# A change to a kernel

A Trainium2 kernel in Tile for eight cores. Each change is traced through the code before it is run; then its result is given, and at the end why.

## The inputs

From the reference program:

~~~python
D_MODEL = 2048
BATCH = 1
SEQ = 256
DEPTH = 1
CTX_LEN = 256
GRID_W = 64
Q_BLOCK = 128
ROPE_THETA = 10000.0
EPS = 1e-6
ADA_CHUNKS = 6
A_HEADS = 16
A_KV_HEADS = 4
A_HEAD_DIM = 128
B_HEADS = 8
B_HEAD_DIM = 64
B_V_DIM = 2 * B_HEAD_DIM
A_Q = A_HEADS * A_HEAD_DIM
A_KV = A_KV_HEADS * A_HEAD_DIM
B_QK = B_HEADS * 2 * B_HEAD_DIM
B_V = B_HEADS * B_V_DIM
KV_WIDTH = 2 * A_KV + B_QK + B_V
IN_WIDTH = KV_WIDTH + A_Q + B_QK + 2 * D_MODEL
D_FF = -(-8 * D_MODEL // (3 * 256)) * 256
kernel_name = "hybrid_gqa_diffattn_prefix_dit_block"
_drawn_inputs = setup_float32
def setup_float32(seed: int = 0) -> dict:
    key = jax.random.key(0)
    ks = jax.random.split(key, 24)
    f32 = jnp.float32
    L = DEPTH
    def w(k, shape, fan_in, s=1.0):
        return jax.random.normal(k, shape, f32) * (s * fan_in ** -0.5)
    def gain(k, shape):
        return 1.0 + 0.05 * jax.random.normal(k, shape, f32)
    return {
        'x': jax.random.normal(ks[0], (BATCH, SEQ, D_MODEL), f32),
        'c': jax.random.normal(ks[1], (BATCH, D_MODEL), f32),
        'ctx': jax.random.normal(ks[2], (BATCH, CTX_LEN, D_MODEL), f32),
        'c_ctx': jax.random.normal(ks[3], (D_MODEL,), f32),
        'w_ada': w(ks[4], (L, D_MODEL, ADA_CHUNKS * D_MODEL), D_MODEL, 0.5),
        'b_ada': 0.02 * jax.random.normal(ks[5], (L, ADA_CHUNKS * D_MODEL), f32),
        'norm1_g': gain(ks[6], (L, D_MODEL)),
        'w_in': w(ks[7], (L, D_MODEL, IN_WIDTH), D_MODEL),
        'q_norm_a': gain(ks[8], (L, A_HEAD_DIM)),
        'k_norm_a': gain(ks[9], (L, A_HEAD_DIM)),
        'q_norm_b': gain(ks[10], (L, B_HEAD_DIM)),
        'k_norm_b': gain(ks[11], (L, B_HEAD_DIM)),
        'lam_q1': 0.1 * jax.random.normal(ks[12], (L, B_HEAD_DIM), f32),
        'lam_k1': 0.1 * jax.random.normal(ks[13], (L, B_HEAD_DIM), f32),
        'lam_q2': 0.1 * jax.random.normal(ks[14], (L, B_HEAD_DIM), f32),
        'lam_k2': 0.1 * jax.random.normal(ks[15], (L, B_HEAD_DIM), f32),
        'subln_g': gain(ks[16], (L, B_V_DIM)),
        'w_br_a': w(ks[17], (L, A_Q, D_MODEL), A_Q),
        'w_br_b': w(ks[18], (L, B_V, D_MODEL), B_V),
        'w_out': w(ks[19], (L, D_MODEL, D_MODEL), D_MODEL),
        'norm2_g': gain(ks[20], (L, D_MODEL)),
        'w_ff_gate': w(ks[21], (L, D_MODEL, D_FF), D_MODEL),
        'w_ff_up': w(ks[22], (L, D_MODEL, D_FF), D_MODEL),
        'w_ff_down': w(ks[23], (L, D_FF, D_MODEL), D_FF),
    }
def setup_float32(seed=0):
    import zlib
    import numpy as np
    out = dict(_drawn_inputs(seed))
    spreads = {}
    factors = {'norm1_g': 8.0,
     'q_norm_a': 8.0,
     'k_norm_a': 8.0,
     'q_norm_b': 8.0,
     'k_norm_b': 8.0,
     'lam_q1': 8.0,
     'lam_k1': 4.166,
     'lam_q2': 64.0,
     'lam_k2': 8.0,
     'subln_g': 7.505,
     'norm2_g': 3.681}
    for name, (base, spread) in spreads.items():
        noise = np.random.default_rng([zlib.crc32(name.encode()), seed]).standard_normal(out[name].shape)
        drawn = base * np.exp(spread * noise) if base else spread * noise
        out[name] = __import__('jax').numpy.asarray(drawn.astype(out[name].dtype))
    for name, factor in factors.items():
        out[name] = (out[name] * factor).astype(out[name].dtype)
    return out
def setup_inputs():
    return {k: jnp.asarray(v).astype(jnp.bfloat16) for k, v in setup_float32(0).items()}
~~~

## The kernel

This version passes the check below. Parts that the changes do not touch are left out, as marked.

~~~python
import math
import numpy as np
import ml_dtypes
import concourse.bass as bass
from concourse.libnrt import PhysicalAddress, get_dma_mask_from_physical, logical_to_physical_core_id
from concourse import mybir
BF = mybir.dt.bfloat16
F32 = mybir.dt.float32
F16 = mybir.dt.float16
AF = mybir.ActivationFunctionType
ALU = mybir.AluOpType
AX = mybir.AxisListType
# ... lines 13 to 26 left out
def _rope_tables():
    def ang(hd):
        nf = hd // 4
        freqs = (10000.0 ** (-np.arange(nf, dtype=np.float32) / nf)).astype(np.float32)
        row = np.repeat(np.arange(4, dtype=np.float32), 64)
# ... lines 32 to 36 left out
def kernel(tc, ins, outs):
    nc = tc.nc
    V, A, P, T, S = nc.vector, nc.scalar, nc.gpsimd, nc.tensor, nc.sync
    SYNC = mybir.DependencyInfo(mybir.DependencyClass.Sync, mybir.DependencyReason.DATA)
    NOSYNC = mybir.DependencyInfo(mybir.DependencyClass.NoSync, mybir.DependencyReason.DATA)
    hist, limit, ordered = [], [LIMIT], []
    def wd(dst, src):
        d = S.dma_start(out=dst, in_=src)
        if len(hist) >= 8:
            tc.add_manual_dep(d.ins, hist[-limit[0]].ins.name, SYNC, reason="bound the loads in flight")
        if ordered:
            tc.add_manual_dep(d.ins, hist[-1].ins.name, NOSYNC, reason="the loads keep their order")
        hist.append(d)
# ... lines 50 to 52 left out
    own_d = nc.inline_tensor(np.repeat(np.eye(8, dtype=np.float32)[:, None, :], 128, axis=1), "own_const")
    rope_d = nc.inline_tensor(_rope_tables(), "rope_const")
    with tc.sbuf_pool(name="cst", bufs=1) as cst, \
# ... lines 56 to 73 left out
        bufA = cst.tile([128, 4144], BF, name="bufA")
# ... lines 75 to 79 left out
        cg = bufA[:, 0:4096].bitcast(F16).rearrange("p (r k n) -> p r k n", r=8, k=16)
        xg = bufB[:].rearrange("p j r n -> p (j r n)").bitcast(F16).rearrange("p (r k n) -> p r k n", r=8, k=16)
        kvg = bufB[:].rearrange("p j r n -> p (j r n)").bitcast(F16).rearrange("p (r n) -> p r n", r=8)
        with tc.collective(replica_groups=GROUPS, shared_outs=[g1[:], gg[:], bufA[:], bufB[:], bufO[:]], sems=16) as cc:
            sem = list(cc.sems)
            def send(dst, src, pat="R p f -> S p R f", form="repeat", s=None):
                s = sem.pop(0) if s is None else s
                inc = cc.remote_dma_broadcast_einops(dst, src, remote_sem=s, **{form: pat})
                return lambda **k: cc.wait_inc(s, inc, acquire=[dst], **k)
            def bcast(*a, block=False, **k):
                send(*a, **k)(block_collective=block)
# ... lines 91 to 124 left out
            pid = S.partition_id()
            S.dma_start(out=xc[:, 0, :], in_=ins["x"][0, bass.ds(pid * 32, 32), :].rearrange("n (q d) -> (n q) d", q=4))
            bav = ins["b_ada"][0].rearrange("(c r j q) -> c r j q", c=6, r=8, j=2)
            wada = ins["w_ada"][0].rearrange("(k p) c -> p k c", p=128)
# ... lines 129 to 134 left out
            for j in range(2):
                S.dma_start(out=sv[50 + 6 * j:56 + 6 * j, :], in_=bav[:, bass.ds(pid, 1), j, :].rearrange("c r q -> (c r) q"))
            S.dma_start(out=sv[48:50, :], in_=ins["norm2_g"][0].rearrange("(r j q) -> r j q", r=8, j=2)[bass.ds(pid, 1), :, :].rearrange("r j q -> (r j) q"))
            wa[1] = load_ada(1)
            m1_done = []
            def ada_mv(w, ch, out2):
                for j in range(2):
# ... lines 142 to 145 left out
                    m1_done.append(e_)
            win = ins["w_in"][0].rearrange("(k p) c -> p k c", p=128)
# ... lines 148 to 157 left out
            def load_wi(segs, dst, width, parts, kk):
                ds = []
                for k0, n in parts:
                    w = slot()[:, 0:n * width].rearrange("p (k c) -> p k c", k=n)
                    for a in range(0, n, kk):
                        m = min(kk, n - a)
                        for o, w_, base, kind in segs:
                            ds.append(wd(w[:, a:a + m, o:o + w_], win[:, k0 + a:k0 + a + m, bass.ds(coff(base, kind), w_)]))
                    for k in range(n):
                        dst[k0 + k] = w[:, k, :]
                return ds
            EN = mybir.EngineType
            with tc.manual_schedule(engines={EN.PE, EN.DVE, EN.Activation, EN.Pool, EN.SP}):
# ... lines 171 to 175 left out
                A.dma_start(out=sv[0:16, :], in_=ins["c"][0].rearrange("(k p) -> k p", p=128))
                A.dma_start(out=sv[16:32, :], in_=ins["c_ctx"][:].rearrange("(k p) -> k p", p=128))
                A.dma_start(out=ident[:], in_=ident_d[:])
                A.dma_start(out=xc[:, 1, :], in_=ins["ctx"][0].rearrange("n (q d) -> (n q) d", q=4))
                A.activation(th[:, 0:1], mhalf[:, 0:1], AF.Tanh)
                P.dma_start(out=grp[:], in_=grp_d[:])
                P.dma_start(out=sv[32:48, :], in_=ins["norm1_g"][0].rearrange("(k p) -> k p", p=128))
                for nm, o, w_ in (('q_norm_a', 0, 128), ('k_norm_a', 128, 128), ('q_norm_b', 256, 64), ('k_norm_b', 320, 64), ('subln_g', 768, 128), ('lam_q1', 512, 64), ('lam_k1', 576, 64)):
                    P.dma_start(out=gv[:, o:o + w_], in_=ins[nm][:, :])
# ... lines 185 to 204 left out
                for i in range(2):
# ... lines 206 to 209 left out
                    if i == 0:
                        s0 = sem.pop(0)
                        inc0 = cc.remote_dma_broadcast_einops(xg.rearrange("p r k n -> p r (k n)"), xst[:, 0, :, :].rearrange("p k n -> p (k n)"),
                                                              remote_sem=s0, repeat="R p f -> S p R f")
                        for nm, o, w_ in (('lam_q2', 640, 64), ('lam_k2', 704, 64), ('k_norm_b', 384, 64)):
                            P.dma_start(out=gv[:, o:o + w_], in_=ins[nm][:, :])
# ... lines 216 to 220 left out
                inc0 += cc.remote_dma_broadcast_einops(g1[:].rearrange("p r a b c -> p r (a b c)"), m1[:].rearrange("p a b c -> p (a b c)"),
                                                       remote_sem=s0, repeat="R p f -> S p R f")
# ... lines 223 to 230 left out
                for d in dA[:4]:
                    tc.add_manual_dep(d.ins, m1_done[-1].ins.name, SYNC, reason="the first exchanges go ahead of the loads")
                cc.wait_inc(s0, inc0, acquire=[g1[:], bufB[:]])
# ... lines 234 to 248 left out
                tc.add_manual_dep(cc.last_trigger.ins, dA[2].ins.name, SYNC, reason="the first loads go ahead of the exchange of ctx")
                for d in mods:
                    tc.add_manual_dep(cc.last_trigger.ins, d.ins.name, SYNC, reason="the buffer of x is free when ctx has come")
# ... lines 252 to 257 left out
            S.dma_start(out=own[:], in_=own_d[:].rearrange("a p r -> p a r")[:, bass.ds(pid, 1), :].rearrange("p a r -> p (a r)"))
            wd(xo[:], ins["x"][0].rearrange("(t p) c -> p t c", p=128)[:, :, bass.ds(pid * 256, 256)])
# ... lines 260 to 264 left out
            wba = wload(ins["w_br_a"], 16, 4)
            wbb = wload(ins["w_br_b"], 8, 4)
# ... lines 267 to 270 left out
            ordered.append(1)
            wot = wload(ins["w_out"], 16, 2)
# ... lines 273 to 290 left out
                    mid()
                P.tensor_tensor(out=rr[:, 0:n], in0=ms[:, 0:n], in1=mhalf[:, 0:n], op=ALU.pow)
                return rr
            ad = cst.tile([128, 4, 2, 2], F32, name="ad")
            gm = cst.tile([128, 2], F32, name="gm")
            A2 = cst.tile([128, 2], F32, name="A2")
            xso0 = cst.tile([128, 256], BF, name="xso0")
            xso1 = cst.tile([128, 262], BF, name="xso1")
            xso = [xso0[:].rearrange("p (j c) -> p j c", j=2), xso1[:, 0:258].rearrange("p (j c) -> p j c", j=2)]
            xoT = cst.tile([128, 2, 256], BF, name="xoT")
            pB, pCB, mas = [], [], []
            bA = bufA[:, 0:4096].rearrange("p (t r h n) -> p t r h n", t=2, r=8, h=2)
            def steps():
                for l_ in (pB, pCB):
                    for _ in range(2):
                        l_.append(bankp("pb"))
                for k in range(16):
                    for rt in range(2):
                        T.matmul(pB[rt][:, 0:384], hT[:, k, 128 * rt:128 * rt + 128], wB[k][:, 0:384], start=(k == 0), stop=(k == 15))
                        yield 0.197
                for c in range(2):
                    for k in range(16):
                        for rt in range(2):
                            T.matmul(pCB[c][:, 128 * rt:128 * rt + 128], hcT[:, k, 128 * rt:128 * rt + 128], wB[k][:, 128 * c:128 * c + 128],
                                     start=(k == 0 and rt == 0), stop=(k == 15 and rt == 1))
                            yield 0.066
                for t in range(2):
                    for ab in range(2):
                        pg = bank("pg")
                        for j in range(2):
                            for k in range(16):
                                T.matmul(pg[:, 128 * j:128 * j + 128], wgt[ab][:, k, 128 * j:128 * j + 128], hT[:, k, 128 * t:128 * t + 128], start=(k == 0), stop=(k == 15))
                                if (j, k) != (1, 15):
                                    yield 0.066
                        A.activation(tg[:, ab, :, 128 * t:128 * t + 128], pg[:, 0:256].rearrange("p (j n) -> p j n", j=2), AF.Tanh, scale=0.5)
                        yield 0.066
                    yield from amerge(t)
            def amerge(t):
                pba = bank("pba")
                for j in range(2):
                    for r in range(8):
                        for hd in range(2):
                            T.matmul(pba[:, 128 * j:128 * j + 128], wba[:, 2 * r + hd, 128 * j:128 * j + 128], bA[:, t, r, hd, :],
                                     start=(r == 0 and hd == 0), stop=(r == 7 and hd == 1))
                            if (j, r, hd) != (1, 7, 1):
                                yield 0.066
                ma = f_tile(256, "ma")
                V.scalar_tensor_tensor(out=ma.rearrange("p (j n) -> p j n", j=2), in0=tg[:, 0, :, 128 * t:128 * t + 128], scalar=1.0,
                                       in1=pba[:, 0:256].rearrange("p (j n) -> p j n", j=2), op0=ALU.add, op1=ALU.mult)
                mas.append(ma)
                yield 0.066
            def x_cols():
                pxo = bankb("pxo")
                for j in range(2):
                    for t in range(2):
                        T.transpose(pxo[:, 256 * j + 128 * t:256 * j + 128 * t + 128], xo[:, t, 128 * j:128 * j + 128], ident[:])
                A.copy(xoT[:].rearrange("p a b -> p (a b)"), pxo[:, 0:512])
            onesh = cst.tile([128, 1], F16, name="onesh")
            scf = cst.tile([128, 16], F32, name="scf")
            gfin = gq[:].bitcast(F16).rearrange("p (a n) -> p a n", a=3)
            gfin4 = scr[:].rearrange("p t n -> p (t n)")[:, 0:384].bitcast(F16).rearrange("p (a n) -> p a n", a=3)
            def mv_acc(w, ks, acc, gfin=gfin, end=16):
                vks, pks = [k for k in range(end) if k % 3 != 1], range(1, end, 3)
                for k in ks:
                    if k % 3 == 1:
                        gt = acc[1] if k == 1 else sq2[:, k // 3 % 2, :]
                        A.activation(gt, w[:, k, :], AF.Copy, scale=scf[:, k:k + 1])
                        if k > 1:
                            P.tensor_tensor(out=gfin[:, 1, :] if k == pks[-1] else acc[1], in0=acc[1], in1=gt, op=ALU.add)
                        continue
                    a = 2 * ((k - (k + 1) // 3) % 2)
                    if k in (0, 2):
                        V.tensor_scalar(out=acc[a], in0=w[:, k, :], scalar1=scf[:, k:k + 1], scalar2=None, op0=ALU.mult)
                    else:
                        V.scalar_tensor_tensor(out=gfin[:, a, :] if k in vks[-2:] else acc[a], in0=w[:, k, :], scalar=scf[:, k:k + 1], in1=acc[a], op0=ALU.mult, op1=ALU.add)
            def mv_sum(gfin=gfin, w=None, ks=()):
                pm = bank("pm")
                for j in range(2):
                    for k in ks:
                        T.matmul(pm[:, j:j + 1], w[:, k, 128 * j:128 * j + 128], sc[:, k, 0:1], start=(k == ks[0]), stop=False)
# ... lines 371 to 376 stand in the diff
                        T.matmul(pm[:, 2 * j:2 * j + 2], wa[ch][:, k, 128 * j:128 * j + 128], sc[:, k, :], start=(k == 0 and j == 0), stop=(k == 15 and j == 1))
                if half == 0:
# ... lines 379 to 385 stand in the diff
                c_ = next(G, 9.0)
                done[0] += 1
                return c_
            def fill(us):
                while us > 0:
                    us -= step()
            def fill_to(n):
                while done[0] < n and step() < 9:
                    pass
            class Attn:
                def __init__(self, insts, vidx, bf, bb):
                    self.bf, self.bb = bf, bb
                    self.insts, self.vidx = insts, vidx
                    self.ps, self.nb, self.pr, self.sm, self.rc, self.st = [], [], [], [], {}, {}
                    self.pt, self.po = {}, {}
                def score(self):
                    for qt, inst in self.insts:
                        ps = self.bf("sc")
                        T.matmul(ps[:], qT[:, inst, 128 * qt:128 * qt + 128], kT[:, inst // 2, :], start=True, stop=True)
                        self.ps.append(ps)
                def soft(self, i):
                    nm = tmp.tile([128, 1], F32, tag="nm", bufs=8, name="nm")
                    V.tensor_reduce(out=nm[:], in_=self.ps[i][:], axis=AX.X, op=ALU.max, negate=True)
                    pr = tmp.tile([128, 512], BF, tag="pr", bufs=4, name="pr")
                    sm = tmp.tile([128, 1], F32, tag="sm", bufs=8, name="sm")
                    A.activation(pr[:], self.ps[i][:], AF.Exp, bias=nm[:], accum_out=sm[:])
                    self.pr.append(pr)
                    self.sm.append(sm)
                def recip(self, i):
                    rc = tmp.tile([128, 1], F32, tag="rc", bufs=8, name="rc")
                    V.reciprocal(rc[:], self.sm[i][:])
                    self.rc[i] = rc
                def trans(self, i):
                    self.pt[i] = self.bb("pT")
                    for m in range(4):
                        T.transpose(self.pt[i][:, m * 128:m * 128 + 128], self.pr[i][:, 128 * m:128 * m + 128], ident[:])
                def copy(self, i, eng):
                    st = tmp.tile([128, 512], BF, tag="st", bufs=4, name="st")
                    (V.tensor_copy if eng is V else A.copy)(st[:], self.pt[i][:, 0:512])
                    self.st[i] = st
                def out(self, i):
                    self.po[i] = self.bf("po")
                    for m in range(4):
                        T.matmul(self.po[i][:, 0:128], self.st[i][:, m * 128:m * 128 + 128], vv[:, m, self.vidx, :], start=(m == 0), stop=(m == 3))
            with tc.manual_schedule(engines={EN.PE, EN.DVE, EN.Activation, EN.Pool}):
                pA = [bank("pa") for _ in range(2)]
                pCA = [bank("pca") for _ in range(2)]
                def proj_A(k0, lat):
                    h_, pb, c0 = (hT, pA, 0) if lat else (hcT, pCA, 256)
                    for k in range(k0, k0 + 4):
                        for rt in range(2):
                            T.matmul(pb[rt][:, 0:384 - c0], h_[:, k, 128 * rt:128 * rt + 128], wA[k][:, c0:384], start=(k == 0), stop=(k == 15))
                proj_A(0, 1)
                pgv = [bankp("pgv") for _ in range(2)]
                T.matmul(pgv[0][:, 0:384], onesb[:], gv[:, 0:384], start=True, stop=True)
                T.matmul(pgv[1][:, 0:384], onesb[:], gv[:, 512:896], start=True, stop=True)
                for o, w_, s_ in ((0, 128, 128 ** -0.5), (128, 128, 1.0), (256, 64, 64 ** -0.5), (320, 64, 1.0)):
                    V.tensor_scalar(out=gq[:, o:o + w_], in0=pgv[0][:, o:o + w_], scalar1=s_, scalar2=None, op0=ALU.mult)
                A.activation(sg[:], pgv[1][:, 256:384], AF.Copy, scale=0.8)
                T.matmul(pgv[1][:, 384:385], gv[:, 128:256], onesb[:, 0:1], start=True, stop=True)
                T.matmul(pgv[1][:, 385:386], gv[:, 320:448], onesb[:, 0:1], start=True, stop=True)
                TB = cst.tile([128, 2, 2, 2, 64], F32, name="TB")
                wait_c()
                modulate(hcT, cg, 1)
                def tables(tb, half, base, segs, rts=(0, 1)):
                    for rt in rts:
                        cosv, sinv = rope[:, rt, base:base + half], rope[:, rt, base + half:base + 2 * half]
                        for i, o in segs:
                            g_ = gq[:, o:o + 2 * half]
                            V.tensor_tensor(out=tb[:, rt, 0, i, :].rearrange("p (h d) -> p h d", h=2), in0=cosv.unsqueeze(1).to_broadcast([128, 2, half]),
                                            in1=g_.rearrange("p (h d) -> p h d", h=2), op=ALU.mult)
                            V.scalar_tensor_tensor(out=tb[:, rt, 1, i, 0:half], in0=sinv, scalar=-1.0, in1=g_[:, half:2 * half], op0=ALU.mult, op1=ALU.mult)
                            V.tensor_tensor(out=tb[:, rt, 1, i, half:2 * half], in0=sinv, in1=g_[:, 0:half], op=ALU.mult)
                tables(TA, 64, 0, ((0, 0), (1, 128)))
                P.memset(onesh[:], 1.0)
                P.tensor_copy(scf[:], sc[:, :, 0])
                for rt in range(2):
                    cosv, sinv, nsin = rope[:, rt, 128:160], rope[:, rt, 160:192], rope[:, rt, 192:224]
                    for i, o in ((0, 320), (1, 256)):
                        g_ = gq[:, o:o + 64]
# ... lines 466 to 483 left out
                for k0, lat in ((0, 0), (4, 0), (8, 1), (8, 0), (12, 1), (12, 0)):
                    proj_A(k0, lat)
                s_kv = sem.pop(0)
                told = cc.remote_sem_update_broadcast(s_kv, release=[bufA[:, 0:4096]]).ins.remote_sem_inc()
# ... lines 488 to 493 left out
                for arm in tc.SwitchCoreId([EN.Pool], n=128):
                    for lg in (arm.logical ^ 1, arm.logical):
                        to = PhysicalAddress.from_phys(logical_to_physical_core_id(lg, arm.node_id_4, trn_type="TRN2"))
                        mask = get_dma_mask_from_physical(arm.pa.phys, to.phys)
                        cc.remote_dma(kvg[:, arm.logical % 2, :], kvf, remote_sem=s_kv, pid=to.pnc, routing_id=to.rid, dma_engine_mask=mask)
                wait_kv = lambda: cc.wait_inc(s_kv, told + 2 * bin(mask).count("1"), acquire=[kvg[:, 0:2, :]])
# ... lines 500 to 558 left out
                sA, incA = sem.pop(0), []
                def heads(qt, f, mid=None):
                    poa = bankb("poa")
                    oas = []
                    for hd in range(2):
# ... lines 564 to 568 left out
                        oas.append(oa)
# ... lines 570 to 575 left out
                    incA.append(cc.remote_dma_broadcast_einops(bufA[:, 2048 * qt:2048 * qt + 2048].rearrange("p (r b) -> p r b", r=8), oT[:, qt, :],
                                                               remote_sem=sA, repeat="R p f -> S p R f"))
# ... lines 578 to 584 left out
                def squares_B():
                    for rt in range(2):
                        x4.append(pB[rt][:, 0:384].rearrange("p (u s d) -> p u s d", u=3, s=2)[:, 0:3:2, :, :])
# ... lines 588 to 595 left out
                def rows_B(rt):
# ... lines 597 to 603 left out
                    xks.append((t1, t2))
# ... lines 605 to 668 left out
                cc.wait_inc(sA, sum(incA), acquire=[bufA[:, 0:4096]], block_collective=False)
# ... lines 670 to 687 left out
                sB, incB = sem.pop(0), []
# ... lines 689 to 704 left out
                def send_B(g, o1, ro, f):
# ... lines 706 to 711 left out
                    for d in held if g else ():
                        tc.add_manual_dep(d.ins, c_.ins.name, SYNC, reason="the exchange of the heads goes ahead of the loads")
                    incB.append(cc.remote_dma_broadcast_einops(bufO[:, :, 128 * g:128 * g + 128], oT[:, 2, 128 * g:128 * g + 128], remote_sem=sB, repeat="R p f -> S p R f"))
# ... lines 715 to 736 left out
                B.recip(3)
                d0 = diff_r(*d0)
                fill(0.85)
                B.out(2)
                B.out(3)
                d1 = diff_r(*diff(1))
                send_B(0, *d0, 1.5)
                send_B(1, *d1, 0.9)
                cc.wait_inc(sB, sum(incB), acquire=[bufO[:]], block_collective=False)
                TAf = TA[:].rearrange("p a b c d -> p (a b c d)")
                acc2 = [TAf[:, 256 * a:256 * a + 256] for a in range(3)]
                acc4 = [ksq[:, 0:256], ksq[:, 256:512], TAf[:, 768:1024]]
                mv_acc(wa[2], range(11), acc2)
                fill_to(192)
                mv_acc(wa[2], range(11, 16), acc2)
                fill(2.9)
                mg = cst.tile([128, 2, 2, 128], BF, name="mg")
                xn_ = cst.tile([128, 2, 2, 128], BF, name="xnew")
                bB = bufB[:].rearrange("p t r (j n) -> p t r j n", j=2)
                bx = [bufA[:, 0:2048].rearrange("p (r j c) -> p r j c", r=8, j=2), bufA[:, 2048:4144].rearrange("p (r c) -> p r c", r=8)[:, :, 0:258].rearrange("p r (j c) -> p r j c", j=2)]
                sent4 = []
                def merge(t):
                    pbb = [bankp("pbb")] * 2 if t == 0 else [bankp("pbb") for _ in range(2)]
                    mb = f_tile(256, "mb")
                    s_, inc = sem.pop(0), 0
                    for j in range(2):
                        for r in range(8):
                            T.matmul(pbb[j][:, 128 * j:128 * j + 128], wbb[:, r, 128 * j:128 * j + 128], bufO[:, r, 128 * t:128 * t + 128], start=(r == 0), stop=(r == 7))
                        if t == 0 and j == 0:
                            continue
                        js = slice(j if t else 0, j + 1)
                        ns = slice(128 * js.start, 128 * js.stop)
                        V.scalar_tensor_tensor(out=mb[:, ns].rearrange("p (j n) -> p j n", n=128), in0=tg[:, 1, js, 128 * t:128 * t + 128], scalar=1.0,
                                               in1=pbb[j][:, ns].rearrange("p (j n) -> p j n", n=128), op0=ALU.add, op1=ALU.mult)
                        sent4.append(V.tensor_tensor(out=mg[:, t, js, :].rearrange("p j n -> p (j n)"), in0=mas[t][:, ns], in1=mb[:, ns], op=ALU.add))
                        inc += cc.remote_dma_broadcast_einops(bufB[:, t, :, ns], mg[:, t, js, :].rearrange("p j n -> p (j n)"), remote_sem=s_, repeat="R p f -> S p R f")
                    cc.wait_inc(s_, inc, acquire=[bufB[:, t, :, :]], block_collective=False)
                sent5, sqs = [], []
                xA = sq2[:].rearrange("p a n -> p (a n)")[:, 0:256].rearrange("p (j n) -> p j n", j=2)
                def out_proj(t):
                    pw = [bankp("pw") for _ in range(2)]
                    xs = xso[t]
                    if t == 0:
                        s_, inc = sem.pop(0), 0
                        for j in range(2):
                            A.activation(xA[:, j, :], xoT[:, j, 0:128], AF.Copy, scale=A2[:, j:j + 1])
                    def resid(j):
                        V.scalar_tensor_tensor(out=xn_[:, t, j, :], in0=pw[j][:, 0:128], scalar=gm[:, j:j + 1], in1=xoT[:, j, 128 * t:128 * t + 128],
                                               op0=ALU.mult, op1=ALU.add)
                    for j in range(2):
                        for jj in range(2):
                            for r in range(8):
                                T.matmul(pw[j][:, 0:128], wot[:, 2 * r + jj, 128 * j:128 * j + 128], bB[:, t, r, jj, :],
                                         start=(jj == 0 and r == 0), stop=(jj == 1 and r == 7))
                        if t == 0:
                            sent5.append(V.scalar_tensor_tensor(out=xs[:, j, 0:128], in0=pw[j][:, 0:128], scalar=gA[:, j:j + 1], in1=xA[:, j, :], op0=ALU.mult, op1=ALU.add))
                            inc += cc.remote_dma_broadcast_einops(bx[0][:, :, j, :], xs[:, j, 0:128], remote_sem=s_, repeat="R p f -> S p R f")
                        else:
                            resid(j)
                            (A.activation(xs[:, j, 0:128], xn_[:, t, j, :], AF.Copy, scale=A2[:, j:j + 1]) if j == 0 else
                             V.tensor_scalar(out=xs[:, j, 0:128], in0=xn_[:, t, j, :], scalar1=A2[:, j:j + 1], scalar2=None, op0=ALU.mult))
                    if t == 0:
                        cc.wait_inc(s_, inc, acquire=[bx[0]], block_collective=False)
                        for j in range(2):
                            resid(j)
                    sqs.append(A.activation(sqb[:, :, 128 * t:128 * t + 128], xn_[:, t, :, :], AF.Square, scale=2048 ** -0.5))
                merge(0)
                mv_acc(wa[4], range(11), acc4, gfin4, 11)
                fill_to(10000)
                merge(1)
                pm = mv_sum()
                V.tensor_tensor(out=ad[:, 0, :, 0], in0=pm[:, 0:2], in1=svT[:, 52:59:6], op=ALU.add)
                V.tensor_scalar(out=gm[:], in0=ad[:, 0, :, 0], scalar1=0.5, scalar2=None, op0=ALU.mult)
                pm = mv_sum(gfin4, wa[4], range(11, 16))
                V.tensor_tensor(out=ad[:, 2, :, 0], in0=pm[:, 0:2], in1=svT[:, 54:61:6], op=ALU.add)
                V.scalar_tensor_tensor(out=A2[:], in0=ad[:, 2, :, 0], scalar=1.0, in1=svT[:, 48:50], op0=ALU.add, op1=ALU.mult)
                gA = cst.tile([128, 2], F32, name="gA")
                V.tensor_tensor(out=gA[:], in0=gm[:], in1=A2[:], op=ALU.mult)
                out_proj(0)
                pm3 = bank("pm")
# ... lines 817 to 822 stand in the diff
            rB = cst.tile([128, 256], F32, name="rB")
            rBc = []
            e5 = bufA[:, 2048:4144].rearrange("p (r c) -> p r c", r=8)
            def row_sums():
                pss = bank("pss")
                for t in range(2):
# ... lines 829 to 835 stand in the diff
                rs2 = cst.tile([128, 2], F32, name="rs2")
                P.tensor_tensor(out=rs2[:], in0=ss2[:], in1=mhalf[:, 0:2], op=ALU.pow)
                return rs2
            def make_rB(rs2):
                prs = bank("prs")
                for t in range(2):
                    V.tensor_scalar(out=drs[:, 0, t, :], in0=ident[:], scalar1=rs2[:, t:t + 1], scalar2=None, op0=ALU.mult)
                    V.scalar_tensor_tensor(out=drs[:, 1, t, :], in0=ident[:], scalar=rs2[:, t:t + 1], in1=drs[:, 0, t, :], op0=ALU.mult, op1=ALU.subtract)
                for i in range(2):
                    T.matmul(prs[:, 0:256], onesk[:], drs[:, i, :, :].rearrange("p t n -> p (t n)"), start=(i == 0), stop=(i == 1))
                rBc.append(V.tensor_copy(rB[:], prs[:, 0:256]))
            fg = ins["w_ff_gate"][0].rearrange("(k p) c -> p k c", p=128)
            fu = ins["w_ff_up"][0].rearrange("(k p) c -> p k c", p=128)
            wg = {}
            lasts = []
            def load_ff(c0, nc_, per):
                for k0 in range(0, 16, per):
                    n = min(per, 16 - k0)
                    w = slot()[:, 0:2 * nc_ * n].rearrange("p (k g c) -> p k g c", k=n, g=2)
                    for k in range(n):
                        wg[c0, k0 + k] = w[:, k, :, :]
                    if c0:
                        lasts.append((k0, n, w))
                    for a, m in ((0, 4), (4, 2), (6, 2)) if c0 == 0 and k0 else [(a, 2) for a in range(0, n, 2)]:
                        for gu, f_ in enumerate((fg, fu)):
                            yield wd(w[:, a:a + m, gu, :], f_[:, k0 + a:k0 + a + m, c0:c0 + nc_])
            lds = []
            for d in load_ff(0, 256, 8):
                lds.append(d)
                if len(lds) == 8:
                    limit[0] += 2
            limit[0] = LIMIT + 1
            c1 = load_ff(256, 448, 4)
            for d in lds[4:]:
                tc.add_manual_dep(d.ins, sent4[2].ins.name, SYNC, reason="the exchange of the merged rows goes ahead of the loads")
            lds = lds[6:]
# ... lines 872 to 879 stand in the diff
            def ff_w(f, gu, k):
                if f == 5:
                    return wl[:, k, :, :].rearrange("p a b -> p (a b)")
                return wg[0, k][:, gu, 128 * f:128 * f + 128] if f < 2 else wg[256, k][:, gu, 128 * f - 256:128 * f - 128]
            V.memset(act[64:128, 5, :], 0.0)
            def ff_one(pb, f, gu, t, k, start, stop):
# ... lines 886 to 892 stand in the diff
                                ff_one(pg[f][gu], f, gu, 0, k, k == 0, False)
                    if (0, k0) in hooks:
# ... lines 895 to 908 stand in the diff
            def ff_mid():
                pg = {f: [bank("pgu") for _ in range(2)] for f in (2, 3)}
                cut = 12
                for k in range(cut):
                    for f in pg:
                        for gu, pb in enumerate(pg[f]):
                            for t in range(2):
                                ff_one(pb, f, gu, t, k, k == 0 and t == 0, False)
                pg4.extend(bankp("pgu") for _ in range(2))
                for gu, pb in enumerate(pg4):
                    for k in range(4):
                        for t in range(2):
                            ff_one(pb, 4, gu, t, k, k == 0 and t == 0, False)
                for f in pg:
                    for gu, pb in enumerate(pg[f]):
                        for k in range(cut, 16):
                            for t in range(2):
                                ff_one(pb, f, gu, t, k, False, k == 15 and t == 1)
                return pg
            def ff_last(f):
                pg = {f: pg4 if f < 5 else [bankp("pgu")]}
                k0 = 4 if f < 5 else 0
                for gu, pb in enumerate(pg[f]):
                    for t in range(2):
                        for k in range(k0, 16):
                            ff_one(pb, f, gu, t, k, k == 0 and t == 0, k == 15 and t == 1)
                return pg
            def ff_ev(pg):
                for f, pb in pg.items():
                    n = 128 if f < 5 else 64
                    pgt = pb[0][0:n]
                    pup = pb[1] if f < 5 else pb[0][64:128]
                    rb = rB[:] if f < 5 else rB[64:128]
                    bs = tmp.tile([128, 2], F32, tag="bs", bufs=4, name="bs")
                    V.tensor_copy(bs[0:n, 0:1], pgt[:, 256:257])
                    bg, bu = bs[0:n, 0:1], bs[0:n, 1:2]
                    ta = f_tile(256, "ta")
                    tu = f_tile(256, "tu")
                    V.tensor_tensor(out=ta[0:n], in0=pgt[:, 0:256], in1=rB[0:n], op=ALU.mult)
                    V.tensor_copy(bs[0:n, 1:2], pup[:, 256:257])
                    V.tensor_tensor(out=tu[0:n], in0=pup[:, 0:256], in1=rb, op=ALU.mult)
                    sl = f_tile(256, "sl")
                    A.activation(sl[0:n], ta[0:n], AF.Silu, bias=bg)
                    ev = V.scalar_tensor_tensor(out=act[0:n, f, :], in0=tu[0:n], scalar=bu, in1=sl[0:n], op0=ALU.add, op1=ALU.mult)
                    evs.append(ev)
            evs = []
            rs2 = []
            accs = [tgb[:, 256 * a:256 * a + 256] for a in range(3)]
            def own_rows(t):
                for r in range(8):
                    c_ = A.activation(xm[:, t, r, :, :], xn_[:, t, :, :], AF.Copy, scale=own[:, r:r + 1])
                    tc.add_manual_dep(c_.ins, sqs[1].ins.name, NOSYNC, reason="the exchange of the rows goes ahead of the copies")
            def gate_mv():
                pm = mv_sum(w=wa[5], ks=range(12, 16))
                gl = cst.tile([128, 2], F32, name="gl")
                V.tensor_tensor(out=gl[:], in0=pm[:, 0:2], in1=svT[:, 55:62:6], op=ALU.add)
                bcast(gg[:], gl[:])
            with tc.manual_schedule(engines={EN.PE, EN.DVE, EN.Activation, EN.Pool}):
                xm = slot()[:, 0:4096].rearrange("p (t r j n) -> p t r j n", t=2, r=8, j=2)
                own_rows(0)
                own_rows(1)
                pg = ff_first({(0, 0): lambda: (rs2.append(row_sums()), rest_c1()), (1, 1, 0): lambda: make_rB(rs2[0])})
                wa[5] = load_ada(5)
                ff_ev(pg)
                pg = ff_mid()
                for i, (k0, n, w) in enumerate(lasts):
                    (V.tensor_copy if i % 2 else A.copy)(wl[:, k0:k0 + n, :, :], w[:, :, :, 384:448])
                mv_acc(wa[5], range(6), accs, end=12)
                ff_ev(pg)
                mv_acc(wa[5], range(6, 12), accs, end=12)
                pg = ff_last(4)
                ff_ev(pg)
                pg = ff_last(5)
                gate_mv()
                ff_ev(pg)
            wdn = [slot()[:, 0:4096].rearrange("p (k c) -> p k c", k=2) for _ in range(3)]
            P.memset(wdn[2][64:128, 1, :], 0.0)
            for h in range(2):
                cs_ = slice(1024 * h, 1024 * h + 1024)
                for k in range(6):
                    w = wdn[k // 2][:, k % 2, cs_]
                    n = min(128, 704 - 128 * k)
                    wd(w[0:n], ins["w_ff_down"][0, 128 * k:128 * k + n, cs_])
            pT = hbuf[:, 4096:8192].rearrange("p (t h s n) -> p t h s n", t=2, h=2, s=8)
            bi = bufB[:].rearrange("p t r n -> p (t r n)").rearrange("p (t h r n) -> p t h r n", t=2, h=2, r=8)
            bo = bufA[:, 0:4096].rearrange("p (t h r n) -> p t h r n", t=2, h=2, r=8)
# ... lines 995 to 997 left out
            def down(t, h, groups, hooks={}):
# ... lines 999 to 1005 left out
                if t == 0:
                    for i in range(2):
                        pds.append((bank if i % 2 else bankp)("pd"))
# ... lines 1009 to 1022 left out
            def scatter(t, hs):
                s_, inc = sem.pop(0), 0
                for h in hs:
                    inc += cc.remote_dma_broadcast_einops(bi[:, t, h, :, :], pT[:, t, h, :, :], remote_sem=s_, rearrange="R p S f -> S p R f")
                return lambda: cc.wait_inc(s_, inc, acquire=[bi[:, t, h, :, :] for h in hs], block_collective=False)
            fins = []
            def gather(t, hs, wait):
                wait()
                s_, inc = sem.pop(0), 0
                for h in hs:
# ... lines 1033 to 1035 left out
                    fins.append((V.tensor_copy if t and h else A.copy)(fin[:, t, h, :], pf[:, 0:128]))
                    inc += cc.remote_dma_broadcast_einops(bo[:, t, h, :, :], fin[:, t, h, :], remote_sem=s_, repeat="R p f -> S p R f")
                cc.wait_inc(s_, inc, acquire=[bo[:, t, h, :, :] for h in hs], block_collective=False)
# ... lines 1039 to 1048 left out
            def store(t, c0, c1, after=None):
                d = S.dma_start(out=outs[0][0, 128 * t:128 * t + 128, c0:c1], in_=bo[:, t, :, :, :].rearrange("p h r n -> p (h r n)")[:, c0:c1])
                if after is not None:
                    tc.add_manual_dep(d.ins, after.ins.name, SYNC, reason="the exchange of the sums goes ahead of the store")
# ... lines 1053 to 1056 left out
~~~

## The check

Each version is built for the chip and then run in the instruction-level simulator with its race detector on. The run must end, and the outputs must be finite and agree with the reference within bounds. A version can fail by a data race, a semaphore race, a deadlock, NaN or inf, wrong values, a read of memory that it has not written, or a refusal by the build. The simulator fills memory that was never written with NaN and refuses most reads of bytes that still belong to an earlier tile. Tile gives a tile its slot at its first write; tiles of one tag take their slots in the order in which the code first writes them, while other ready work may be reordered; a deadlock over slots is found when the kernel is built. The race detector takes semaphore waits and drains, with what follows from them, as order. Queue order serves between TensorE's matmuls and transposes, except in the row-tile case below; on another engine it does not order a compute instruction's write after an earlier compute instruction's read, whatever the distance. It also counts as data races, when nothing orders them, two engines on one PSUM bank and 32-partition quadrant, reads included; two matmuls from different row tiles of one tiling mode into one bank and quadrant; and two Pool instructions in which different Q7 cores both read or both write the same 16 partitions, the cores being counted from each operand's start partition. A wait on an engine's compute instruction covers its earlier compute instructions. Most reads of SBUF or PSUM bytes last written under another tensor's name are refused, padding included.

## Change 1, to the kernel above

~~~diff
--- before.py
+++ after.py
@@ -371,6 +371,7 @@
                     for a in range(3):
                         T.matmul(pm[:, j:j + 1], gfin[:, a, 128 * j:128 * j + 128], onesh[:], start=(a == 0 and not ks), stop=(a == 2))
                 return pm
+            shift, s5 = [], []
             def matvec(ch, pm, half):
                 for j in range(2):
                     for k in range(8 * half, 8 * half + 8):
@@ -379,7 +380,7 @@
                     return
                 V.tensor_tensor(out=ad[:, ch - 2, :, :], in0=pm[:, 0:4].rearrange("p (j c) -> p j c", j=2),
                                 in1=svT[:, 50 + ch:57 + ch:6].unsqueeze(2).to_broadcast([128, 2, 2]), op=ALU.add)
-                V.tensor_copy(xso[1][:, :, 128], ad[:, 1, :, 0])
+                shift.append(V.tensor_copy(xso[1][:, :, 128], ad[:, 1, :, 0]))
             G = steps()
             done = [0]
             def step():
@@ -817,6 +818,8 @@
                 matvec(3, pm3, 0)
                 out_proj(1)
                 matvec(3, pm3, 1)
+                s5.append(sem.pop(0))
+                s5.append(cc.remote_dma_broadcast_einops(bufA[:, 2048:4144].rearrange("p (r c) -> p r c", r=8)[:, :, 0:258], xso1[:, 0:258], remote_sem=s5[0], repeat="R p f -> S p R f"))
             onesk = cst.tile([128, 128], BF, name="onesk")
             P.memset(onesk[:], 1.0)
             drs = cst.tile([128, 2, 2, 128], BF, name="drs")
@@ -829,7 +832,8 @@
                     for j in range(2):
                         T.matmul(pss[:, t:t + 1], sqb[:, j, 128 * t:128 * t + 128], onec[:], start=(j == 0), stop=(j == 1))
                 sqs.append(V.tensor_copy(xso1[:, 258:262].bitcast(F32), pss[:, 0:2]))
-                bcast(bufA[:, 2048:4144].bitcast(F32).rearrange("p (r c) -> p r c", r=8), xso1[:].bitcast(F32))
+                inc = cc.remote_dma_broadcast_einops(bufA[:, 2048:4144].bitcast(F32).rearrange("p (r c) -> p r c", r=8)[:, :, 129:131], xso1[:].bitcast(F32)[:, 129:131], remote_sem=s5[0], repeat="R p f -> S p R f")
+                cc.wait_inc(s5[0], s5[1] + inc, acquire=[bufA[:, 2048:4144]], block_collective=False)
                 ss2 = cst.tile([128, 2], F32, name="ss2")
                 V.reduce_sum(ss2[:], e5[:, :, 258:262].bitcast(F32).rearrange("p r t -> p t r"), axis=AX.X)
                 V.tensor_scalar(out=ss2[:], in0=ss2[:], scalar1=EPS, scalar2=None, op0=ALU.add)
@@ -872,8 +876,8 @@
             for d in lds:
                 tc.add_manual_dep(d.ins, sent5[1].ins.name, SYNC, reason="the exchange of the rows goes ahead of the loads")
             def rest_c1():
-                for d in lds[-2:]:
-                    tc.add_manual_dep(d.ins, sqs[2].ins.name, SYNC, reason="the exchange of the rows goes ahead of the loads")
+                for d in lds[-4:]:
+                    tc.add_manual_dep(d.ins, shift[0].ins.name, SYNC, reason="the exchange of the rows goes ahead of the loads")
                 for i, d in enumerate(c1):
                     if i < 5:
                         tc.add_manual_dep(d.ins, sqs[2].ins.name, SYNC, reason="the exchange of the rows goes ahead of the loads")
@@ -886,7 +890,7 @@
                 T.matmul(pb[:, 128 * t:256 + t - 128 * (1 - t)], ff_w(f, gu, k), bx[t][:, k // 2, k % 2, :], start=start, stop=stop)
             def ff_first(hooks):
                 pg = {f: [bankp("pgu") for _ in range(2)] for f in (0, 1)}
-                for k0, n in ((0, 3), (3, 1), (4, 4), (8, 4), (12, 2)):
+                for k0, n in ((0, 3), (3, 1), (4, 4), (8, 4)):
                     for gu in range(2):
                         for f in pg:
                             for k in range(k0, k0 + n):
@@ -895,14 +899,14 @@
                         hooks[0, k0]()
                 for f in pg:
                     for gu, pb in enumerate(pg[f]):
-                        for k in range(14):
+                        for k in range(12):
                             ff_one(pb, f, gu, 1, k, False, False)
                         if (1, f, gu) in hooks:
                             hooks[1, f, gu]()
                 for f in pg:
                     for gu, pb in enumerate(pg[f]):
                         for t in range(2):
-                            for k in range(14, 16):
+                            for k in range(12, 16):
                                 ff_one(pb, f, gu, t, k, False, k == 15 and t == 1)
                 return pg
             pg4 = []
~~~

### Trace

1. The hunks in order.
 - a: new lists `shift, s5 = [], []`.
 - b: the copy into `xso[1][:, :, 128]` is kept and its instruction appended to `shift`.
 - c: after `matvec(3, pm3, 1)`, `s5` takes a popped semaphore and the increment of a broadcast of `xso1[:, 0:258]` into columns 0:258 of each of the eight 262-column rows of `bufA[:, 2048:4144]`.
 - d: in `row_sums` the whole-row `bcast` becomes a broadcast of fp32 columns 129:131 on the same semaphore, then one wait for both.
 - e: in `rest_c1`, `lds[-2:]` behind `sqs[2]` becomes `lds[-4:]` behind `shift[0]`.
 - f: `ff_first` drops chunk (12, 2), and 14 becomes 12 in the two later loops.

2. Shapes of the two sends. `xso1` is [128, 262] BF, so its fp32 view has 131 columns. The target span has 4144 - 2048 = 2096 bf16 columns, 262 per row for r = 8, and as fp32 1048 columns, 131 per row. The first send covers bf16 columns 0 to 257, bytes 0 to 515 of a row. The second covers fp32 columns 129 and 130, bytes 516 to 523. They are disjoint and together cover 524 bytes, the whole row. Source [128, 258] goes to [128, 8, 258], and [128, 2] to [128, 8, 2], the form `repeat="R p f -> S p R f"` takes. Byte 516 is a multiple of 4, so the fp32 view is aligned. Shapes close.

3. Is every byte of the first send written before it? `xso[1]` is `xso1[:, 0:258]` as j = 2, c = 129. In `out_proj(1)`, `xs[:, j, 0:128]` is written by ScalarE for j = 0 (columns 0:128) and VectorE for j = 1 (129:257). Columns 128 and 257 come from `shift.append(V.tensor_copy(xso[1][:, :, 128], ad[:, 1, :, 0]))`. That copy runs in `matvec(3, pm3, 1)`, since `half == 0` returns before it. All three writes precede the send in the code and carry tracked dependencies. The tail 258:262 is not read by it. `sqs.append(V.tensor_copy(xso1[:, 258:262].bitcast(F32), pss[:, 0:2]))` writes the tail before the second send. This copy may run while the first DMA still reads `xso1`, but on other bytes. No unwritten read and no overlap on the source.

4. Can a peer's first send land while this core still reads the target? The span 2048:4096 held the heads for t = 1: `amerge(1)` reads `bA[:, 1, r, hd, :]` with TensorE. The first send no longer waits for the row sums, so the chain has to be followed without them. On this core, the `amerge(1)` matmuls feed `pba`, VectorE writes `ma`, and `merge(1)` adds `mas[1]` into `mg` before its sends. `fill_to(10000)` exhausts the generator before `merge(1)`, so `mas[1]` exists. On a peer, `out_proj(1)` reads `bB[:, 1, ...]`, acquired by `cc.wait_inc(s_, inc, acquire=[bufB[:, t, :, :]], ...)` of `merge(1)`, which counts the increments of every core. Its `pw` goes through VectorE and ScalarE into `xso1`, and only then can its first send read that. So reader, `ma`, `mg`, semaphore, `pw`, `xso1`, send: every link is a semaphore or a tracked dependency, and the row sums are not needed for it. The neighbour 0:2048 (`bx[0]`) is not touched. This race suspicion closes.

5. Can the shared semaphore be met too early? The pop `s5.append(sem.pop(0))` replaces the pop inside `bcast`. Between the two places no printed line pops another one, so count and order hold. There is one wait, for `s5[1] + inc`. If one send adds a and the other b at each receiver, the sum a + b is reached only when all increments of both have come from all cores; any subset falls short. The Trainium skill's DMA page warns that a wait can pass on another DMA's early increments when two share one semaphore. That concerns a wait for a partial count; here no intermediate value is waited on. `s5` is filled in the earlier block, and `row_sums` is called from the hook in the later one, so `s5[0]` and `s5[1]` exist.

6. Readers after the wait. The wait acquires `bufA[:, 2048:4144]`, the full span. `V.reduce_sum` over `e5[:, :, 258:262]` and `ff_one` with t = 1 on `bx[1]` come after it in the code. In `ff_first`, hook (0, 0) runs `row_sums` after chunk (0, 3), and the chunks use only t = 0, that is `bx[0]`. The first t = 1 read follows. The later reuse as `bo` lies behind these reads, as the gather depends on the feed-forward results. Closed.

7. Could the queues form a cycle? If the sends sit on the Pool queue, as `SwitchCoreId([EN.Pool], ...)` suggests, the first one waits for `shift[0]`, which needs `pm3`, `wa[3]` and `svT`, none of which stands behind that send. The second waits for `pss` and needs `sqb` from both squares of `out_proj`. Every core issues both sends before it waits for the others' increments on this semaphore. No core-to-core cycle.

8. The loads. `load_ff(0, 256, 8)` yields 4 pieces times 2 for k0 = 0 and 3 times 2 for k0 = 8: 14. After `lds = lds[6:]` eight stay, original indices 6 to 13. `lds[-4:]` are indices 10 to 13: k = 12, 13 and k = 14, 15 for both weights. They wait for `shift[0]`, an instruction earlier on VectorE than `sqs[2]`. Does `shift[0]` need one of these loads? Its predecessors are `out_proj(1)` and `matvec(3)`, which read `wot`, `bufB` and `wa[3]`, not `wg`. The load of `wa[3]` is in a left-out line. In the passing code indices 12 and 13 already waited for `sqs[2]`, which follows this copy in VectorE's order, and the loads 10 to 13 are consecutive in one generator, so the `wa[3]` load cannot stand between 10 and 12. The first five of `c1` keep `sqs[2]`, whose matmuls come after k = 0 to 2 only, so TensorE reaches them without k = 12. No cycle.

9. Accumulation in `ff_first`. For t = 0 the chunks cover k = 0..2, 3, 4..7 and 8..11; `start` is set at k = 0 only. It clears the bank's written-bits, so t = 1, k = 0 without `start` overwrites columns 128:257, and t = 0 columns 0:128 keep their sums. The t = 1 loop covers k = 0..11. The last loop adds k = 12..15 for t = 0, then for t = 1. Each half gets 12 + 4 = 16 products, and the last matmul, t = 1 and k = 15, carries `stop`. The hook (1, 1, 0) is still reached at f = 1, gu = 0. No product is lost or doubled.

10. Slots and space. No tile is added. `wg[0, k]` tiles have their last reads in `ff_first` in both versions, and `c1` takes its slots at the same place in the code. The names `shift` and `s5` collide with nothing printed; left-out lines could only be guessed at.

11. Weighing. The riskiest access is the earlier broadcast into `bufA[:, 2048:4144]`. It is closed by the wait of `merge(1)` on all cores' `mg`, each of which follows that core's `amerge(1)` reads. The semaphore sum, written bytes, loads and k ranges all close. A small doubt stays with left-out lines and with how the builder treats two sends over one span. The forecast is a pass.

Verdict before the run: it passes the check (chance of passing: 86 in 100).

### Result

The version passed the check.

## Why change 1 passed

A near version produced NaN or inf:

~~~text
concourse.bass_interp.WorkerFailure: Worker process crashed during simulation: 8 (exit code 1)
Worker 8 raised bass_rust.NonfiniteError: xso1_397 has 1 nan elements, 0.1953125%
~~~

From that version to this one:

~~~diff
--- before.py
+++ after.py
@@ -833,5 +833,5 @@
                         T.matmul(pss[:, t:t + 1], sqb[:, j, 128 * t:128 * t + 128], onec[:], start=(j == 0), stop=(j == 1))
                 sqs.append(V.tensor_copy(xso1[:, 258:262].bitcast(F32), pss[:, 0:2]))
-                inc = cc.remote_dma_broadcast_einops(e5[:, :, 258:262], xso1[:, 258:262], remote_sem=s5[0], repeat="R p f -> S p R f")
+                inc = cc.remote_dma_broadcast_einops(bufA[:, 2048:4144].bitcast(F32).rearrange("p (r c) -> p r c", r=8)[:, :, 129:131], xso1[:].bitcast(F32)[:, 129:131], remote_sem=s5[0], repeat="R p f -> S p R f")
                 cc.wait_inc(s5[0], s5[1] + inc, acquire=[bufA[:, 2048:4144]], block_collective=False)
                 ss2 = cst.tile([128, 2], F32, name="ss2")
~~~

The delicate place is the dtype of the second send. Columns 258:262 of `xso1` hold two fp32 row sums, written by `V.tensor_copy(xso1[:, 258:262].bitcast(F32), pss[:, 0:2])`. The near version sent the same bytes as four bf16 values, `xso1[:, 258:262]`, and stopped with "xso1_397 has 1 nan elements, 0.1953125%". That percentage is 1 of 512, which is 128 partitions times 4 bf16 columns. The first send's operand has 128 times 258 = 33024 elements, so of the two sends only the second one's operand fits. The low half of an fp32 number is arbitrary mantissa bits; read as bf16 it can have an all-ones exponent and a nonzero fraction, a NaN. The sum itself was finite. The line that prevents it is `xso1[:].bitcast(F32)[:, 129:131]`, with a target of the same view: the same bytes 516 to 523 of each 524-byte row, checked as numbers of the type they have. That rule is read from the message, whose percentage counts bf16 elements, and from the repair, which changes only the view of the same bytes.

The other risks close as well. The first send reads only bf16 columns 0:258, all written before it. One wait covers `s5[1] + inc` and acquires all of `bufA[:, 2048:4144]`, so no partial count is used. A peer's early write into that span comes after this core's `amerge(1)` reads, through `mas[1]`, `mg` and the wait in `merge(1)`.

On a chip. No chip run of this version is shown, and a pass in the simulator leaves that open.

The trace in hindsight. The forecast was right. Steps 4, 5 and 9 decided it: reuse of `bufA`, the joint count, and 12 + 4 = 16 products per half. Step 2 recounted the fp32 view and found it aligned, but did not see that the view also keeps fp32 halves from being tested as bf16; the trace thus missed the place where the near version broke. Step 7 rested on a guess about the Pool queue, and step 8 inferred the place of the left-out `wa[3]` load from the earlier dependencies. The pass settles, for the simulator, the doubt about two sends over one span on one semaphore.

To carry over. When a broadcast of mixed data is split, check that each part is sent under the dtype its bytes were written in, since the simulator tests the operand's values in the view given; then check that one wait counts both parts and acquires the whole target.
